# A change to a kernel

A Trainium2 kernel in raw Bass. Each change is traced through the code before it is run; then its result is given, and at the end why.

## The inputs

From the reference program:

~~~python
D_MODEL = 2048
BATCH = 1
SEQ = 256
DEPTH = 2
N_A_LAYERS = DEPTH // 2
N_B_LAYERS = DEPTH - N_A_LAYERS
RMS_EPS = 1e-6
E_A = D_MODEL
POOL_WINDOWS = (2, 4, 8, 16)
N_POOL_GROUPS = len(POOL_WINDOWS)
POOL_GROUP_DIM = E_A // N_POOL_GROUPS
HEAD_DIM = 128
HEADS_PER_GROUP = D_MODEL // HEAD_DIM
DILATED_PAIRS = ((128, 1), (512, 4), (2048, 16))
N_DIL_GROUPS = len(DILATED_PAIRS)
E_B = HEADS_PER_GROUP * HEAD_DIM
ROPE_THETA = 10000.0
NEG_INF = -1e30
N_A_LAYERS_2 = DEPTH // 2
N_B_LAYERS_2 = DEPTH - N_A_LAYERS_2
GM_WIDTH = 2 * D_MODEL
GM_GROUPS = 16
GM_GROUP_DIM = GM_WIDTH // GM_GROUPS
CHUNK = 128
N_HEADS = 16
QK_NOPE_DIM = 128
QK_ROPE_DIM = 64
V_HEAD_DIM = 128
Q_LORA_RANK = 512
KV_LORA_RANK = 512
ATTN_WIDTH = N_HEADS * V_HEAD_DIM
Q_BLOCK = 128
EPS = 1e-6
_drawn_inputs = setup_inputs
def setup_inputs(seed=0):
    out = dict(first_inputs(seed))
    for name, value in second_inputs(seed + 1).items():
        if name != "x":
            out[name + "_2"] = value
    return out
def setup_inputs(seed=0):
    import zlib
    import numpy as np
    out = dict(_drawn_inputs(seed))
    spreads = {}
    factors = {'norm_kv': 3.822,
     'norm_b': 3.725,
     'ada_b_2': 3.884,
     'norm_g_2': 8.0,
     'a_ln_g_2': 8.0,
     'a_ln_b_2': 8.0,
     'a_b_s_2': 3.958,
     'kv_ada_b_2': 8.0,
     'kv_norm_g_2': 8.0,
     'kv_g_kva_2': 23.758,
     'kv_g_kn_2': 24.285,
     'kv_g_kr_2': 27.996,
     'b_g_qa_2': 8.0,
     'b_g_qn_2': 26.569,
     'b_g_qr_2': 30.241}
    for name, (base, spread) in spreads.items():
        noise = np.random.default_rng([zlib.crc32(name.encode()), seed]).standard_normal(out[name].shape)
        drawn = base * np.exp(spread * noise) if base else spread * noise
        out[name] = __import__('jax').numpy.asarray(drawn.astype(out[name].dtype))
    for name, factor in factors.items():
        out[name] = (out[name] * factor).astype(out[name].dtype)
    return out
~~~

## The kernel

This version passes the check below. Parts that the changes do not touch are left out, as marked.

~~~python
from contextlib import ExitStack
import concourse.bass as bass
from concourse import mybir
ALU = mybir.AluOpType
ACT = mybir.ActivationFunctionType
AX_X = mybir.AxisListType.X
F32 = mybir.dt.float32
F32R = mybir.dt.float32r
P = 128
D = 2048
S = 256
NT = S // P
NB = 512
KC = D // P
CPU = 4
# ... lines 16 to 24 left out
PRODUCTS = [
    ("in_a", 8, NB, 4), ("grp", 4, NB, 1), ("out_a", 4, NB, 4), ("kv", 8, NB, 4),
# ... lines 27 to 40 left out
UNIT0 = starts([(name, n * u) for name, n, _, u in PRODUCTS])
# ... lines 42 to 84 left out
ADA0 = {"in_a": 0, "out_a": 4, "kv": 6, "in_b": 10, "out_b": 14, "in_v": 16, "in_uz": 20, "out_g": 28}
# ... lines 86 to 88 left out
VECTORS = [("norm_a", 16), ("scale_a", 16), ("norm_kv", 16), ("norm_b", 16),
# ... lines 90 to 99 left out
        self.eng, self.sem, self.base, self.n = eng, sem, 0, 0
# ... lines 101 to 125 left out
def build(nc, x, x_turned, units, ada_units, vectors, tables, masks, pools, rope_2, spatial, norm_row, c_row, ln_rows, g_kr, g_qr, out):
    with ExitStack() as ctx:
        def sb(name, shape, dt=F32):
            return ctx.enter_context(nc.sbuf_tensor(name, shape, dt))
        def sem(name):
            return ctx.enter_context(nc.semaphore(name))
        res = sb("res", [P, NT, D])
        side = sb("side", [P, NT, D])
        side_flat = side[:].rearrange("p t n -> p (t n)")
        xa = [sb("xa_hi", [P, KC, S], F32R), sb("xa_lo", [P, KC, S], F32R)]
        xb = [sb("xb_hi", [P, KC, S], F32R), sb("xb_lo", [P, KC, S], F32R)]
        raw = [sb(f"raw{i}", [P, CPU * NB]) for i in range(2)]
        w_hi = [sb(f"w_hi{i}", [P, CPU * NB], F32R) for i in range(2)]
# ... lines 139 to 146 left out
        xt = wide[:, KC * S:].rearrange("p (c s) -> p c s", c=KC)
# ... lines 148 to 164 left out
        silu_row = sb("silu_row", [P, D])
# ... lines 166 to 173 left out
        weighed = res
# ... lines 175 to 179 left out
        kr_twice = small[:, 512:768].rearrange("p (t n) -> p t n", t=NT)
        kr_t, squares = silu_row[:, 4 * S:5 * S], silu_row[:, 0:2 * NB].rearrange("p (t n) -> p t n", t=NT)
        def row_group(g):
            return (rbuf, ubuf)[g // 2 % 2][:, g % 2, :]
        def at_(a, start, n):
            return a[:, start:start + n] if isinstance(start, int) else a[:, bass.ds(start, n)]
        def v(name, c=0, n=1):
# ... lines 187 to 193 stand in the diff
        ws_in, g_in, stored = sem("ws_in"), sem("g_in"), sem("stored")
        row_in, row_read = sem("row_in"), sem("row_read")
        gain_ready, root_row = sem("gain_ready"), sem("root_row")
        weighted, squared = sem("weighted"), sem("squared")
        gated = sem("gated")
        last_added = sem("last_added")
        factor_ready, scaled = sem("factor_ready"), sem("scaled")
        inv_ready, xa_ready = sem("inv_ready"), sem("xa_ready")
        raw_in = [sem(f"raw_in{i}") for i in range(2)]
        hi_done, lo_done, half_used = sem("hi_done"), sem("lo_done"), sem("half_used")
# ... lines 204 to 216 left out
        c_in, c_ready, roped = sem("c_in"), sem("c_ready"), sem("roped")
# ... lines 218 to 231 left out
        def _(sp):
            def load_xt(i):
                a, b = X_PIECES[i]
                sp.dma_start(xt[:, a:b, :], x_turned[:, a:b, :]).then_inc(xt_in[i], 16)
# ... lines 236 to 238 left out
            def load_unit(n0, step=0, j=0):
                src = units[n0] if isinstance(j, int) else units[bass.ds(n0 + step * j, 1)].rearrange("u p n -> (u p) n")
                if n0 >= 2:
                    sp.wait_ge(lo_done, 2 * (n0 - 2) + 2 + 2 * step * j)
                sp.dma_start(raw[n0 % 2][:], src).then_inc(raw_in[n0 % 2], 16)
            def load_ada(m0, step=0, j=0):
                if m0 >= 2:
                    sp.wait_ge(ada_steps, m0 - 1 + step * j)
                src = ada_units[m0] if isinstance(j, int) else ada_units[bass.ds(m0 + step * j, 1)].rearrange("u p n -> (u p) n")
                sp.dma_start(ada_raw[m0 % 2][:], src).then_inc(ada_in[m0 % 2], 16)
            sp.dma_start(raw[0][:, HALF:], units[0][:, HALF:]).then_inc(raw_in[0], 16)
            load_unit(1)
            load_xt(3)
            load_xt(4)
            load_xt(5)
            load_unit(2)
            sp.dma_start(vec[:, KC:], vectors[:, KC:]).then_inc(vec_in, 16)
# ... lines 256 to 272 stand in the diff
                    load_ada(4 + i, 2, j)
            n0, m0 = UNIT0["grp"] + 4, 8 * ADA0["out_a"] + 2
            for n in range(4):
                load_unit(n0 + n)
                load_ada(m0 - 4 + n)
            sp.dma_start(mask[:], masks).then_inc(mask_in, 16)
            with Loop(sp, (UNIT0["in_b"] - UNIT0["out_a"]) // 2) as j:
                for i in range(2):
                    load_unit(UNIT0["out_a"] + 4 + i, 2, j)
                    load_ada(m0 + i, 2, j)
            n0, m0 = UNIT0["in_b"] + 4, 8 * ADA0["in_b"] + 2
            for j, table in enumerate(ADA_STEPS):
                for q in range(SET_UNITS if j < 4 else GATE_UNITS):
                    load_unit(n0)
                    n0 += 1
                    for _ in range(table.get(q, 0)):
                        load_ada(m0)
                        m0 += 1
            with Loop(sp, (UNIT0["out_g"] - UNIT0["out_b"]) // 2) as j:
                for i in range(2):
                    load_unit(n0 + i, 2, j)
                    load_ada(m0 + i, 2, j)
            n0, m0 = UNIT0["out_g"] + 4, 8 * ADA0["out_g"] + 2
            sp.dma_start(mask[:, 0:640], rope_2).then_inc(mask_in, 16)
            with Loop(sp, (ADA_UNITS - m0) // 2) as j:
                for i in range(2):
                    load_unit(n0 + i, 2, j)
                    load_ada(m0 + i, 2, j)
            n0 += ADA_UNITS - m0
            while n0 < UNIT0["dkv"]:
                load_unit(n0)
                n0 += 1
            while n0 < UNIT0["in_q"]:
                sp.wait_ge(lo_done, 2 * (n0 - 2) + 2)
                dst, src = (a.rearrange("p (i n) -> p i n", i=2)[:, :, 0:CPU // 2 * width(n0)] for a in (raw[n0 % 2][:], units[n0]))
                sp.dma_start(dst, src).then_inc(raw_in[n0 % 2], 16)
                n0 += 1
            with Loop(sp, (UNITS - n0) // 2) as j:
                for i in range(2):
                    load_unit(n0 + i, 2, j)
            assert (UNITS - n0) % 2 == 0 and (ADA_UNITS - m0) % 2 == 0
            for j in range(3):
                sp.wait_ge(res_ready, 8 + j + 1)
                sp.dma_start(out.rearrange("(t p) n -> p t n", p=P)[:, :, j * NB:(j + 1) * NB],
                             res[:, :, j * NB:(j + 1) * NB]).then_inc(stored, 16)
            for t in range(NT):
                sp.wait_ge(res_ready if t else last_added, 8 + 4 if t else 2)
                sp.dma_start(out[t * P:(t + 1) * P, 3 * NB:], res[:, t, 3 * NB:]).then_inc(stored, 16)
# ... lines 321 to 327 stand in the diff
            pool.wait_ge(squared, 2 * 4)
            pool.dma_start(rows[:], norm_row.to_broadcast([P, D])).then_inc(row_in, 16)
            with Loop(pool, 8) as j:
                pool.wait_ge(turned, TURN0["yg"])
                pool.wait_ge(ws_ready, 1 + j)
                pool.dma_start(ws_raw, spatial[bass.ds(j, 1)].rearrange("u p n -> (u p) n")).then_inc(ws_in, 16)
                pool.wait_ge(row_read, 4 + j)
                pool.dma_start(rows[:, 0:2 * NB], ln_rows[bass.ds(j, 1)].to_broadcast([P, 2 * NB])).then_inc(row_in, 16)
# ... lines 336 to 346 left out
        def _(pe):
# ... lines 348 to 353 left out
            def product(name, b, X, units_of=4, cols=NB, bs=0, us=0, j=0, first_group=None, chunk0=0, ahead=None,
                        qs=None, n0=None, then=None, b0=None, split=None, before=None, mid=None, by_tile=False, first=0, by_chunk=False, ahead_at=0):
                b0 = BLOCK0[name] + b if b0 is None else b0
                qs = range(units_of) if qs is None else qs
                n0 = UNIT0[name] + b * units_of if n0 is None else UNIT0[name] + n0
                ps = [banks[2 * (b0 % 2) + t] for t in range(NT)]
                if qs[0] == 0:
                    pe.wait_ge(bank_free[b0 % 2], 2 * (b0 // 2) + 2 + bs * j)
                for n, q in enumerate(qs, n0):
                    slot = n % 2
# ... lines 364 to 369 stand in the diff
                        c = CPU * q + cc
                        half, at = cc // 2, cc // 2 * HALF + cc % 2 * cols
                        if by_chunk and c < 2:
                            if t == 0:
                                pe.wait_ge(lo_done if c else first_lo_done, 1)
                        elif cc % 2 == 0 and t == 0:
                            pe.wait_ge(lo_done, 2 * n + half + 1 + 2 * us * j)
                        if by_chunk and t == 0:
                            pe.wait_ge(x_split, c + 1)
                        hi, lo = (w[slot][:, at:at + cols] for w in (w_hi, w_lo))
                        if ahead is not None and c % 2 == ahead_at and t == 0:
                            turn_ahead(*ahead, c // 2)
                        if first and c == 0 and t == 0:
                            pe.wait_ge(chunk_lo, first)
                        elif first_group is not None and (c % 2 == 0 or first and c == 1) and t == 0:
                            g = first_group + c // 2
                            if split is None:
                                pe.wait_ge(turn_free[g % 2], g // 2 + 2)
                            else:
# ... lines 389 to 394 stand in the diff
                            last.then_inc(half_used, 1)
                        elif by_tile and t == 0 and cc == CPU - 1:
                            last.then_inc(tile_done, 1)
                        if mid is not None and t == NT - 1:
                            mid(q, cc)
                    if then is not None:
                        then(n - n0)
# ... lines 402 to 433 left out
            def in_a(j, first):
                product("in_a", 0, xa, bs=2, us=8, j=j, by_chunk=first)
                product("in_a", 1, xa, bs=2, us=8, j=j)
                if first:
                    pe.wait_ge(pool_in, 16)
                    pe.wait_ge(tab_in, 16)
                pe.wait_ge(bank_free[BLOCK0["in_a"] % 2], 4 + 2 * j)
# ... lines 441 to 451 left out
            peeled(pe, 4, in_a)
# ... lines 453 to 465 left out
            def turn_residual(g):
                b0 = BLOCK0["out_a"] + g // 2
                pe.wait_ge(bank_free[b0 % 2], read_out(b0))
                turn(TURN0["xb"] + g, tiles(res, 2 * P * g))
# ... lines 470 to 473 left out
            for b in range(4):
                product("out_a", b, xa, first_group=None if b else TURN0["ya"],
                        then=turn_last_gated if b == 0 else lambda q: turn_residual(2 * b - 2 + q) if q < 2 else None)
            def kv(j, first):
                product("kv", 0, xb, bs=2, us=8, j=j, first_group=TURN0["xb"] if first else None,
                        then=turn_last_residual if first else None)
# ... lines 480 to 524 left out
            for j in range(4):
                for b in range(3):
                    product("in_b", 3 * j + b, xa, then=lambda q: set_step(j, 4 * b + q),
                            before=None if j or b else await_rows)
            for b in range(4):
                product("in_b", 12 + b, xa, then=lambda q: set_step(4, 4 * b + q))
# ... lines 531 to 535 left out
            def turn_sum(g):
                b0 = BLOCK0["out_b"] + g // 2
                pe.wait_ge(bank_free[b0 % 2], read_out(b0))
                turn(TURN0["xg"] + g, tiles(res, 2 * P * g))
# ... lines 540 to 543 left out
            def turn_by_tile(g0, src, at, ready, values):
                for i in range(2):
                    await_turn_bank(g0 + i)
                for t in range(NT):
                    pe.wait_ge(ready, values[t])
                    for i in range(2):
                        for cc in range(2):
                            cols = src[:, t, at + (2 * i + cc) * P:at + (2 * i + cc + 1) * P]
                            last = pe.transpose(turn_bank[(g0 + i) % 2][:, cc * S + t * P:cc * S + (t + 1) * P], cols, ident)
# ... lines 553 to 555 left out
            turn_by_tile(TURN0["xg"] + 6, res, 3 * NB, bank_free[b0 % 2], (read_out(b0) - 1, read_out(b0)))
# ... lines 557 to 561 left out
            def in_v(j, first):
                for i in range(2):
                    now = first and i == 0
                    product("in_v", i, xa, bs=2, us=8, j=j, first_group=TURN0["xg"] if now else None,
                            split=lambda g: g + 1, first=1 if now else 0)
            peeled(pe, 4, in_v)
            turn_gates("gate0")
            def in_uz(j, before):
                k0 = SMALL0["in_uz"]
                product("in_uz", 0, xa, bs=2, us=8, j=j)
# ... lines 572 to 576 left out
                product("in_uz", 1, xa, bs=2, us=8, j=j)
# ... lines 578 to 590 left out
            for half, X in enumerate((xb, xa)):
                g0 = TURN0["yg"] + 8 * half
                for b in range(4):
                    last = half and b == 3
                    product("out_g", 4 * half + b, X, first_group=None if b else g0, qs=range(3) if last else None,
                            n0=None)
                    if last:
                        product("out_g", 7, X, qs=(3,), n0=4 * 7 + 3, by_tile=True)
# ... lines 599 to 605 left out
            for b in range(2):
                product("dkv", b, xb, cols=288, first_group=None if b else TURN0["xq"],
                        ahead=None if b else (TURN0["xq"], side), ahead_at=1, split=lambda g: 8 + g + 1, first=0 if b else 2)
            product("in_q", 0, xa, first_group=0, split=lambda g: 16 + g + 1)
# ... lines 610 to 622 left out
            product("in_q", 1, xa, then=latents)
# ... lines 624 to 638 left out
            for i in range(2):
                product("uq", i, xb, units_of=1, cols=2 * QW, chunk0=CQ0, b0=Z_BLOCK0 + i)
# ... lines 641 to 685 left out
            def z_uq(j, before):
                for h in range(2):
                    product("z_uq", None, xa, b0=Z_BLOCK0 + 2, bs=2, us=6, j=j, qs=(2 * h, 2 * h + 1), n0=3 * h,
                            mid=first_queries if before is None else None,
                            then=lambda q: latent_step(3 * h + q, j, before))
                    product("z_uq", None, xb, units_of=1, cols=2 * QW, chunk0=CQ0, b0=UQ_BLOCK0 + 2 + 2 * h, bs=4, us=6,
# ... lines 692 to 713 left out
        def _(act):
            steps = Chain(act, act_steps)
            def hi_half(n0, i, us=0, j=0):
# ... lines 717 to 720 left out
                act.activation(half_of(w_hi, n0, i), half_of(raw, n0, i), ACT.Copy).then_inc(hi_done, 1)
            def split_hi(n0, us=0, j=0):
                if n0 >= UNITS:
                    return
                for i in range(2):
                    hi_half(n0, i, us, j)
            def after(name, b, bs=0, us=0, j=0, units_of=4, skip=0):
                n0 = UNIT0[name] + b * units_of
                for q in range(skip, units_of):
                    split_hi(n0 + 2 + q, us, j)
                act.wait_ge(half_used, 2 * (n0 + units_of) + 2 * us * j)
                b0 = BLOCK0[name] + b
                return b0 % 2, [banks[2 * (b0 % 2) + t] for t in range(NT)]
            def only_split(name, b, us=0, j=0, units_of=4, skip=0):
                n0 = UNIT0[name] + b * units_of
                for q in range(skip, units_of):
                    split_hi(n0 + 2 + q, us, j)
# ... lines 738 to 762 left out
            def residual_rms(most, most_value, whole, value):
                act.wait_ge(most, most_value)
                junk = side[:, 1, :]
                for t in range(NT):
                    steps.did(act.activation(junk[:, 0:3 * NB], res[:, t, 0:3 * NB], ACT.Square, scale=float(D) ** -0.5,
# ... lines 768 to 772 left out
                for t in range(NT):
                    steps.did(act.activation(junk[:, 3 * NB:], res[:, t, 3 * NB:], ACT.Square,
# ... lines 775 to 790 left out
            def chunk(X, c):
                return X[0][:, c, :] if isinstance(c, int) else X[0][:, bass.ds(c, 1), :].rearrange("p c s -> p (c s)")
            def first_hi(i):
                act.wait_ge(first_in[i], 16)
                at = slice(i * NB, (i + 1) * NB)
                act.activation(w_hi[0][:, at], raw[0][:, at], ACT.Copy).then_inc(hi_done if i else first_hi_done, 1)
            def split_turned(unit, groups):
                for g in range(8):
                    groups(g)
                    if g == 5:
                        split_hi(unit + 2)
                    elif g == 7:
                        split_hi(unit + 3)
            act.dma_start(raw[0][:, 0:NB], units[0][:, 0:NB]).then_inc(first_in[0], 16)
            act.dma_start(vec[:, 0:KC], vectors[:, 0:KC]).then_inc(gain_in, 16)
            act.dma_start(raw[0][:, NB:HALF], units[0][:, NB:HALF]).then_inc(first_in[1], 16)
            act.wait_ge(bank_free[0], 1)
            act.activation(stat[:, 87:88], stat[:, 72:73], ACT.Copy)
            def turned_hi(c):
                act.wait_ge(xt_in[X_PIECE_OF[c]], 16)
# ... lines 811 to 817 stand in the diff
                    act.wait_ge(raw_in[0], 16)
                    hi_half(0, 1)
                    hi_half(1, 0)
                elif c % 2:
# ... lines 822 to 837 stand in the diff
                    act.wait_ge(turned, TURN0["pool"] + 2 * j)
                else:
# ... lines 840 to 846 stand in the diff
                for i in range(2):
                    hi_of(TURN0["pool"] + i, lambda cc: chunk(xb, 4 * j + 2 * i + cc), gs=2, j=j)
            peeled(act, 4, in_a, steps)
            for j in range(4):
                only_split("grp", j, units_of=1)
                if j:
                    for i in range(2):
                        g = 2 * (j - 1) + i
                        hi_of(TURN0["ya"] + g, lambda cc: chunk(xa, 2 * g + cc), lambda cc: v("scale_a", 2 * g + cc))
# ... lines 856 to 861 left out
            def sum_block(b):
                b0 = BLOCK0["out_a"] + b
                act.wait_ge(bank_free[b0 % 2], read_out(b0))
                for t in range(NT):
                    steps.did(act.activation(wide[:, (2 * b + t) * NB:(2 * b + t + 1) * NB], res[:, t, b * NB:(b + 1) * NB], ACT.Square,
                                             accum_out=block_sums[:, t, b:b + 1]))
            for b in range(4):
                for q in range(4):
                    split_hi(UNIT0["out_a"] + 4 * b + q + 2)
                    if b == 0 and q == 0:
                        for g in (6, 7):
                            hi_of(TURN0["ya"] + g, lambda cc: chunk(xa, 2 * g + cc), lambda cc: v("scale_a", 2 * g + cc))
# ... lines 874 to 877 left out
            split_hi(UNIT0["kv"] + 2)
# ... lines 879 to 886 left out
            split_hi(UNIT0["kv"] + 3)
            act.dma_start(held, res[:]).then_inc(spilled, 16)
            def kv(j, first):
                only_split("kv", 0, 8, j, skip=2 * first)
                par, ps = after("kv", 1, us=8, j=j)
                act.wait_ge(inv_ready, 2)
                for t in range(NT):
                    act.activation(at_(values[:, t, :], NB * j, NB), ps[t][:], ACT.Copy, scale=stat[:, 4 + t:5 + t])\
                        .then_inc(bank_free[par], 1)
                for i in range(2):
                    for cc in range(2):
                        c = 4 * j + 2 * i + cc
                        last = act.activation(chunk(xa, c), at_(side_flat, c * S, S), ACT.Copy,
# ... lines 900 to 909 left out
            def take_gate(b):
# ... lines 911 to 913 left out
                par = (GATE_BLOCK0 + b) % 2
                for t in range(NT):
                    act.activation(rbuf[:, t, :], banks[2 * par + t][:], ACT.Silu, scale=stat[:, 4 + t:5 + t])                        .then_inc(bank_free[par], 1)
# ... lines 917 to 946 left out
            def square_plain(b):
                b0 = BLOCK0["out_b"] + b
                act.wait_ge(bank_free[b0 % 2], read_out(b0))
                for t in range(NT):
                    steps.did(act.activation(ubuf[:, t, :], res[:, t, b * NB:(b + 1) * NB], ACT.Square,
# ... lines 952 to 961 left out
            for q in range(16):
                if q == 0:
                    act.wait_ge(gated, 4)
                    act.dma_start(res[:], held).then_inc(reloaded, 16)
                elif q == 4:
                    act.wait_ge(gain_ready, 1)
                if q < 15:
                    split_hi(UNIT0["out_b"] + q + 2)
# ... lines 970 to 996 left out
            for g in range(8):
                act.wait_ge(scaled, g + 1)
                for cc in range(2):
                    c = 2 * g + cc
                    last = act.activation(chunk(xa, c), row_group(g)[:, cc * S:(cc + 1) * S], ACT.Identity,
# ... lines 1002 to 1007 left out
                if g in (3, 5):
                    split_hi(UNIT0["in_v"] + 2 + (g - 3) // 2)
# ... lines 1010 to 1026 left out
            def in_v(j, first):
                for b in range(2):
                    par, ps = after("in_v", b, us=8, j=j, skip=2 * first * (b == 0))
                    for t in range(NT):
                        act.activation(at_(vmix[:, t, :], 2 * NB * j + b * NB, NB), ps[t][:], ACT.Gelu_apprx_tanh)\
                            .then_inc(bank_free[par], 1)
# ... lines 1033 to 1040 left out
            def in_uz(j, before):
                par, ps = after("in_uz", 0, us=8, j=j)
                k = SMALL0["in_uz"] + 1
                act.wait_ge(small_free[k % 2], small_read(k) - 1 + j)
                for t in range(NT):
                    act.activation(ubuf[:, t, :], ps[t][:], ACT.Gelu_apprx_tanh).then_inc(bank_free[par], 1)
# ... lines 1047 to 1049 left out
                par, ps = after("in_uz", 1, us=8, j=j)
                for t in range(NT):
                    act.activation(rbuf[:, t, :], ps[t][:], ACT.Silu).then_inc(bank_free[par], 1)
# ... lines 1053 to 1058 left out
            for half in range(2):
                for b in range(4):
                    n0 = UNIT0["out_g"] + 16 * half + 4 * b
                    for q in range(3 if half and b == 3 else 4):
                        split_hi(n0 + 2 + q)
                        if half == 1 and b and q == 1:
                            act.wait_ge(res_ready, 4 + b)
                            for t in range(NT):
                                steps.did(act.activation(ubuf[:, t, :], res[:, t, (b - 1) * NB:b * NB], ACT.Square,
                                                         accum_out=block_sums[:, t, b - 1:b]))
                    if half == 0:
                        for i in range(2):
                            g = 8 + 2 * b + i
                            hi_of(TURN0["yg"] + g, lambda cc: chunk(xa, 2 * (g - 8) + cc))
# ... lines 1073 to 1079 left out
            for t in range(NT):
                act.wait_ge(res_ready if t else last_added, 8 if t else 1)
                steps.did(act.activation(ubuf[:, t, :], res[:, t, 3 * NB:], ACT.Square, accum_out=stat[:, 68 + t:69 + t]))
# ... lines 1083 to 1085 left out
                if t == 0:
                    split_hi(UNIT0["dkv"] + 1)
# ... lines 1088 to 1090 left out
            for g in range(8):
# ... lines 1092 to 1095 left out
                if g in (3, 5):
                    split_hi(UNIT0["dkv"] + 2 + (g - 3) // 2)
# ... lines 1098 to 1101 left out
            for q in range(4):
                split_hi(n0 + q)
                late_modulated(q)
                if q == 1:
                    act.wait_ge(half_used, 2 * n0)
                    par, ps = BLOCK0["dkv"] % 2, [banks[2 * (BLOCK0["dkv"] % 2) + t] for t in range(NT)]
                    for t in range(NT):
                        act.activation(ubuf[:, t, 0:288], ps[t][:, 0:288], ACT.Copy).then_inc(bank_free[par], 1)
            act.wait_ge(mod_ready, ADA_BLOCKS)
            for q in range(2):
                split_hi(UNIT0["in_q"] + q)
                late_modulated(4 + q)
            act.wait_ge(half_used, 2 * UNIT0["in_q"])
            par = (BLOCK0["dkv"] + 1) % 2
            ps = [banks[2 * par + t] for t in range(NT)]
            for t in range(NT):
                steps.did(act.activation(ubuf[:, t, 288:NB], ps[t][:, 0:224], ACT.Copy))
                act.activation(small[:, t * RD:(t + 1) * RD], ps[t][:, 224:288], ACT.Copy).then_inc(bank_free[par], 1)
# ... lines 1120 to 1125 left out
            for q in range(2):
                split_hi(UNIT0["in_q"] + 2 + q)
                late_modulated(6 + q)
            par, ps = after("in_q", 0, skip=2)
            act.wait_ge(rows_split, 8 + 8)
            for t in range(NT):
                steps.did(act.activation(rbuf[:, t, :], ps[t][:], ACT.Copy))
                act.activation(junk[t], ps[t][:], ACT.Square, accum_out=stat[:, 18 + t:19 + t]).then_inc(bank_free[par], 1)
            act.wait_ge(bank_free[par], 2 * (BLOCK0["in_q"] // 2) + 4)
# ... lines 1135 to 1139 left out
            for q in range(3):
                split_hi(UNIT0["in_q"] + 4 + 2 + q)
# ... lines 1142 to 1145 left out
            split_hi(UNIT0["in_q"] + 4 + 2 + 3)
            def take_gates(b0, n, at, bs=0, us=0, j=0):
                act.wait_ge(half_used, 2 * n + 2 * us * j)
                for t in range(NT):
                    act.activation(at_(side[:, t, :], at, NB), banks[2 * (b0 % 2) + t][:], ACT.Silu)\
# ... lines 1151 to 1153 left out
            def ukv(b, j):
                par, ps = after("ukv", b, us=2, j=j, units_of=1)
                for t in range(NT):
                    src = ps[t][:].rearrange("p (h k n) -> p h k n", h=2, k=2)
# ... lines 1158 to 1162 left out
                    act.activation(rbuf[:, t, b * S:(b + 1) * S].rearrange("p (h n) -> p h n", h=2),
                                   src[:, :, 0, :], ACT.Copy).then_inc(bank_free[par], 1)
                b0 = BLOCK0["ukv"] + b
                act.wait_ge(bank_free[par], 2 * (b0 // 2) + 4 + 2 * j)
# ... lines 1167 to 1186 left out
            def queries(b0, n, freed, bs=0, us=0, gs=0, j=0):
                act.wait_ge(half_used, 2 * (n + 1) + 2 * us * j)
                act.wait_ge(turned, freed + gs * j)
                par = b0 % 2
                for t in range(NT):
                    src = banks[2 * par + t][:, 0:2 * QW].rearrange("p (h n) -> p h n", h=2)
                    steps.did(act.activation(rbuf[:, t, 0:2 * P].rearrange("p (h n) -> p h n", h=2),
                                             src[:, :, 0:P], ACT.Copy))
                    act.activation(rbuf[:, t, 2 * P:2 * P + 2 * RD].rearrange("p (h n) -> p h n", h=2),
                                   src[:, :, P:QW], ACT.Copy).then_inc(bank_free[par], 1)
                act.wait_ge(bank_free[par], read_out(b0) + bs * j)
# ... lines 1198 to 1215 left out
            def latent_step(q, n0, j, before, queried):
# ... lines 1217 to 1224 left out
                split_hi(n0 + q + 2, 6 if queried else 0, j)
# ... lines 1226 to 1241 left out
            split_hi(UNIT0["uq"] + 2)
            copy_keys(1, 3)
            queries(Z_BLOCK0, UNIT0["uq"], g0)
            split_hi(UNIT0["uq"] + 3)
# ... lines 1246 to 1254 left out
            for b in range(4):
                if b < 2:
                    split_hi(UNIT0["out_q"] + 8 + b)
# ... lines 1258 to 1260 left out
        def _(dve):
            steps = Chain(dve, dve_steps)
            def lo_half(n0, i, us=0, j=0):
                dve.wait_ge(hi_done, 2 * n0 + i + 1 + 2 * us * j)
                dve.tensor_tensor(half_of(w_lo, n0, i), half_of(raw, n0, i), half_of(w_hi, n0, i), ALU.subtract)\
                    .then_inc(lo_done, 1)
            def split_lo(n0, us=0, j=0):
                if n0 >= UNITS:
                    return
                for i in range(2):
                    lo_half(n0, i, us, j)
            def add_ada(m0, ms=0, j=0):
                dve.wait_ge(ada_in[m0 % 2], 16 * (m0 // 2 + 1) + 8 * ms * j)
                c = m0 % 8 // 2
                if m0 % 2 or m0 < 0:
                    dve.wait_ge(ada_steps, m0 + ms * j)
                elif m0 >= 8 or not isinstance(j, int):
                    dve.wait_ge(mod_ready, m0 // 8 + ms // 8 * j)
                dve.tensor_tensor_reduce(out=ada_raw[m0 % 2][:], in0=ada_raw[m0 % 2][:],
                                         in1=silu_row[:, m0 % 2 * 2 * NB:(m0 % 2 + 1) * 2 * NB], scale=1.0,
                                         scalar=ada_acc[:, c:c + 1] if m0 % 2 else 0.0, op0=ALU.mult, op1=ALU.add,
                                         accum_out=ada_acc[:, c:c + 1]).then_inc(ada_steps, 1)
            def splits(name, b, us=0, j=0, units_of=4, ada=None, ms=8, then=None, skip=0):
                n0 = UNIT0[name] + b * units_of
                for q in range(skip, units_of):
                    split_lo(n0 + 2 + q, us, j)
                    if ada is not None:
                        add_ada(ada + q, ms, j)
                    if then is not None and q in then:
                        then[q]()
            def after(name, b, us=0, j=0, units_of=4, ada=None, ms=8, then=None, skip=0):
                splits(name, b, us, j, units_of, ada, ms, then, skip)
                n0 = UNIT0[name] + b * units_of
                dve.wait_ge(half_used, 2 * (n0 + units_of) + 2 * us * j)
                b0 = BLOCK0[name] + b
                return b0 % 2, [banks[2 * (b0 % 2) + t] for t in range(NT)]
# ... lines 1297 to 1301 left out
            def chunk(X, i, c):
                return X[i][:, c, :] if isinstance(c, int) else X[i][:, bass.ds(c, 1), :].rearrange("p c s -> p (c s)")
            def lo_of(g0, X, c0, hi_count, scale=None, shift=None, free=True, gs=0, hs=0, j=0):
                dve.wait_ge(hi_turned, hi_count + hs * j)
                if shift is not None:
                    for cc in range(2):
                        steps.did(dve.tensor_scalar(tmp[:, cc * S:(cc + 1) * S], chunk(X, 0, c0 + cc), -1.0, shift(cc),
                                                    ALU.mult, ALU.add))
                    steps.wait()
                for cc in range(2):
                    src, hi, lo = turn_bank[g0 % 2][:, cc * S:(cc + 1) * S], chunk(X, 0, c0 + cc), chunk(X, 1, c0 + cc)
# ... lines 1313 to 1337 left out
            def residual_rows(n_rms):
                for t in range(NT):
# ... lines 1340 to 1342 left out
                    dve.tensor_scalar(side[:, t, 0:NB], res[:, t, 0:NB], stat[:, 4 + t:5 + t], None, ALU.mult)\
                        .then_inc(rows_begun, 1)
            def more_rows(b):
                at = slice(b * NB, (b + 1) * NB)
                for t in range(NT):
                    dve.tensor_scalar(side[:, t, at], res[:, t, at], stat[:, 4 + t:5 + t], None, ALU.mult).then_inc(rows_begun, 1)
            def rope(ps, b0, bs=0, j=0, pieces=tuple((t, at) for t in range(NT) for at in (0, S))):
                free = bank_free[b0 % 2]
                h2 = HD // 2
                for t, at in pieces:
                    src, dst = ps[t][:, at:at + S], rbuf[:, t, at:at + S]
# ... lines 1354 to 1372 left out
            def add_gated(b0, gates, blocks, at):
# ... lines 1374 to 1380 left out
                for t in range(NT):
                    cols = at_(res[:, t, :], at, NB)
                    last = dve.tensor_tensor(cols, cols, rbuf[:, t, :], ALU.add)
                last.then_inc(res_ready, 1)
            def add_last_out():
                n0, m0, b0 = UNIT0["out_g"] + 28, 8 * ADA0["out_g"] + 28, BLOCK0["out_g"] + 7
                for q in range(3):
                    split_lo(n0 + 2 + q)
                    add_ada(m0 + q)
                dve.wait_ge(res_ready, 7)
                for t in range(NT):
# ... lines 1392 to 1395 left out
                    dve.tensor_tensor(res[:, t, 3 * NB:], res[:, t, 3 * NB:], rbuf[:, t, :], ALU.add)\
                        .then_inc(res_ready if t else last_added, 1)
            def add_out(half, b):
# ... lines 1399 to 1402 left out
                after("out_g", n, ada=8 * ADA0["out_g"] + 4 * n, then={3: lambda: take_ada(ADA0["out_g"] + n // 2)} if n % 2 else None)
# ... lines 1404 to 1408 left out
            def first_lo(i):
                dve.wait_ge(hi_done if i else first_hi_done, 1)
                at = slice(i * NB, (i + 1) * NB)
                dve.tensor_tensor(w_lo[0][:, at], raw[0][:, at], w_hi[0][:, at], ALU.subtract)\
                    .then_inc(lo_done if i else first_lo_done, 1)
            def split_turned(stage, groups, unit=0):
                for g in range(8):
                    groups(g)
                    if g in (5, 7):
                        q = (g - 5) // 2
                        split_lo(UNIT0[stage] + unit + 2 + q)
            def turned_lo(c):
                dve.wait_ge(x_hi, c + 1)
# ... lines 1422 to 1427 stand in the diff
                    first_lo(c)
                elif c == 3:
                    lo_half(0, 1)
                    lo_half(1, 0)
                elif c % 2:
                    lo_half((c + 1) // 4, (c + 1) // 2 % 2)
            lo_half(UNIT0["in_a"] + 4, 1)
# ... lines 1435 to 1447 stand in the diff
            peeled(dve, 4, in_a, steps)
            for j in range(4):
                par, ps = after("grp", j, units_of=1, ada=8 * ADA0["out_a"] - 4 + j,
                                then={0: lambda: take_ada(ADA0["out_a"] - 1)} if j == 3 else None)
                if j >= 2:
                    dve.wait_ge(turned, TURN0["ya"] + 2 * (j - 1))
                y = ubuf if j % 2 else rbuf
                for t in range(NT):
                    dve.tensor_tensor(y[:, t, :], ps[t][:], side[:, t, j * NB:(j + 1) * NB], ALU.mult)\
                        .then_inc(bank_free[par], 1)
                if j:
                    for g in (2 * j - 2, 2 * j - 1):
                        lo_of(TURN0["ya"] + g, xa, 2 * g, HI0["ya"] + g + 1, lambda cc: v("scale_a", 2 * g + cc))
            def lo_residual(g):
                lo_of(TURN0["xb"] + g, xb, 2 * g, HI0["xb"] + g + 1, lambda cc: v("norm_kv", 2 * g + cc))
            def add_block_a(b):
                b0 = BLOCK0["out_a"] + b
                dve.wait_ge(half_used, 2 * (UNIT0["out_a"] + 4 * b + 4))
                for t in range(NT):
                    at = slice(b * NB, (b + 1) * NB)
                    dve.tensor_tensor(res[:, t, at], res[:, t, at], banks[2 * (b0 % 2) + t][:], ALU.add)\
                        .then_inc(bank_free[b0 % 2], 1)
            n0, m0 = UNIT0["out_a"] + 2, 8 * ADA0["out_a"]
            for b in range(4):
                for q in range(4):
                    if b == 3 and q == 3:
                        add_block_a(b)
                    split_lo(n0 + 4 * b + q)
                    if b == 0 and q == 0:
                        for g in (6, 7):
                            lo_of(TURN0["ya"] + g, xa, 2 * g, HI0["ya"] + g + 1, lambda cc: v("scale_a", 2 * g + cc))
                    add_ada(m0 + 4 * b + q)
                    if b % 2 and q == 3:
                        take_ada(ADA0["out_a"] + b // 2, 0)
# ... lines 1482 to 1485 left out
            for q in range(2):
                split_lo(n0 + 16 + q)
                add_ada(m0 + 16 + q)
# ... lines 1489 to 1498 left out
            def kv(j, first):
                par, ps = after("kv", 0, us=8, j=j, ada=8 * ADA0["kv"], skip=2 * first)
                dve.wait_ge(turned, TURN0["k"] + 2 * j)
                rope(ps, BLOCK0["kv"], 2, j, ((0, 0), (0, S)))
                splits("kv", 1, 8, j, ada=8 * ADA0["kv"] + 4,
                       then={0: lambda: rope(ps, BLOCK0["kv"], 2, j, ((1, 0), (1, S))),
                             3: lambda: take_ada(ADA0["kv"], j=j)})
                for i in range(2):
                    dve.wait_ge(hi_turned, HI0["xb"] + 8 + i + 1 + 2 * j)
                    for cc in range(2):
                        c = 4 * j + 2 * i + cc
                        last = dve.scalar_tensor_tensor(out=chunk(xa, 1, c), in0=at_(side_flat, c * S, S),
                                                        scalar=at_(vec, VEC0["norm_b"] + c, 1), in1=chunk(xa, 0, c),
# ... lines 1512 to 1517 left out
            def mask_scores(k):
                ps = [small_bank[(k + i) % 2] for i in range(3)]
                for i, (dst, src, m) in enumerate((
                        (soft0.rearrange("p (g n) -> p g n", g=DIL), ps[0][:, 0:384].rearrange("p (g n) -> p g n", g=DIL), diagonal),
                        (ubuf_flat[:, 0:512], ps[1][:], mask[:, 0:512]),
                        (ubuf_flat[:, 512:768], ps[2][:, 0:256], mask[:, 512:768]))):
# ... lines 1524 to 1564 left out
            def set_step(j, q, m):
# ... lines 1566 to 1599 left out
                for i in range(ADA_STEPS[j].get(q, 0)):
                    add_ada(m + i)
                    if (m + i) % 8 == 7:
                        take_ada((m + i) // 8)
            m0 = 8 * ADA0["in_b"]
# ... lines 1605 to 1613 left out
            def add_tile(b, t):
                b0 = BLOCK0["out_b"] + b
                dst = res[:, t, b * NB:(b + 1) * NB]
# ... lines 1617 to 1620 left out
            def weigh_tile(b, t):
# ... lines 1622 to 1626 left out
                dve.tensor_tensor(rbuf[:, t, :], res[:, t, b * NB:(b + 1) * NB], rows[:, b * NB:(b + 1) * NB], ALU.mult)\
                    .then_inc(weighted, 1)
            n0, m0 = UNIT0["out_b"], 8 * ADA0["out_b"]
            for q in range(16):
# ... lines 1631 to 1635 left out
                if q != 15:
                    split_lo(n0 + 2 + q)
                    if q == 1:
                        split_heads(3)
                    add_ada(m0 + q)
                if q == 7:
                    take_ada(ADA0["out_b"])
# ... lines 1643 to 1668 left out
            def lo_group(g):
                for cc in range(2):
# ... lines 1671 to 1675 left out
                    last = dve.scalar_tensor_tensor(out=chunk(xa, 1, c), in0=row_group(g)[:, cc * S:(cc + 1) * S],
                                                    scalar=mod[:, MOD0["shift0"] + c:MOD0["shift0"] + c + 1],
                                                    in1=chunk(xa, 0, c), op0=ALU.add, op1=ALU.subtract)
# ... lines 1679 to 1686 left out
            for g in range(8):
# ... lines 1688 to 1692 left out
                if g in (3, 5):
                    n = (g - 3) // 2
                    split_lo(UNIT0["in_v"] + 2 + n)
                    add_ada(m0 + 15 + n)
                    if n == 0:
                        take_ada(ADA0["out_b"] + 1)
            add_ada(m0 + 17)
            def split_rows(X, c, n):
                if n == 0:
                    for cc in range(2):
                        dve.wait_ge(rows_out if cc else chunk_hi, 1 if cc else 2)
                        src = rbuf[:, 0, cc * S:(cc + 1) * S]
                        steps.did(dve.tensor_copy(X[0][:, c + cc, :], src))
                        steps.wait()
                        dve.tensor_tensor(X[1][:, c + cc, :], src, X[0][:, c + cc, :], ALU.subtract)\
# ... lines 1708 to 1711 left out
                hi, lo = (X[i][:, c:c + 2, :].rearrange("p c s -> p (c s)") for i in range(2))
# ... lines 1713 to 1715 left out
            def in_v(j, first):
                if first:
# ... lines 1718 to 1721 left out
                for b in range(2):
                    par, ps = after("in_v", b, us=8, j=j, ada=8 * ADA0["in_v"] + 4 * b, skip=2 * first * (b == 0),
                                    then={3: lambda: take_ada(ADA0["in_v"], j=j)} if b else None)
                    dve.wait_ge(bank_free[par], read_out(BLOCK0["in_v"] + b) + 2 * j)
# ... lines 1726 to 1728 left out
                for t in range(NT):
                    cols = at_(res[:, t, :], NB * j, NB)
                    last = dve.scalar_tensor_tensor(out=cols, in0=cols, scalar=stat[:, 84 + t:85 + t], in1=at_(rows, NB * j, NB),
# ... lines 1732 to 1744 left out
            def in_uz(j, before, last_half):
                k0 = SMALL0["in_uz"]
                cols = bass.ds(NB * j, NB)
                par, ps = after("in_uz", 0, us=8, j=j, ada=8 * ADA0["in_uz"])
# ... lines 1749 to 1753 left out
                for t in range(NT):
                    steps.did(dve.tensor_scalar(vmix[:, t, cols], vmix[:, t, cols], stat[:, 62 + t:63 + t],
# ... lines 1756 to 1758 left out
                for t in range(NT):
                    last = dve.tensor_tensor(vmix[:, t, cols], vmix[:, t, cols], rows[:, 0:NB], ALU.mult)
                steps.did(last)
                steps.wait()
                for t in range(NT):
                    last = dve.tensor_tensor(vmix[:, t, cols], vmix[:, t, cols], rows[:, NB:2 * NB], ALU.add)
# ... lines 1765 to 1999 left out
def kernel(**inputs):
# ... lines 2001 to 2038 left out
    ada = [w.reshape(2, D // 2, -1, P).transpose(2, 0, 3, 1).reshape(-1, P, D // 2)
# ... lines 2040 to 2062 left out
~~~

## The check

Each version is built for the chip and then run in the instruction-level simulator with its race detector on. The run must end, and the outputs must be finite and agree with the reference within bounds. A version can fail by a data race, a semaphore race, a deadlock, NaN or inf, wrong values, a read of memory that it has not written, or a refusal by the build. The simulator fills memory that was never written with NaN and refuses most reads of bytes that still belong to an earlier tile. The race detector takes semaphore waits and drains, with what follows from them, as order. Queue order serves between TensorE's matmuls and transposes, except in the row-tile case below; on another engine it does not order a compute instruction's write after an earlier compute instruction's read, whatever the distance. It also counts as data races, when nothing orders them, two engines on one PSUM bank and 32-partition quadrant, reads included; two matmuls from different row tiles of one tiling mode into one bank and quadrant; and two Pool instructions in which different Q7 cores both read or both write the same 16 partitions, the cores being counted from each operand's start partition. A wait on an engine's compute instruction covers its earlier compute instructions. Most reads of SBUF or PSUM bytes last written under another tensor's name are refused, padding included.

## Change 1, to the kernel above

~~~diff
--- before.py
+++ after.py
@@ -187,7 +187,7 @@
             return vec[:, VEC0[name] + c:VEC0[name] + c + n]
         banks = [ctx.enter_context(nc.psum_tensor(f"bank{i}", [P, NB], F32)) for i in range(8)]
         turn_bank, small_bank = banks[4:6], banks[6:8]
-        x_in, x_hi, x_split = sem("x_in"), sem("x_hi"), sem("x_split")
+        x_in, x_hi, x_split = [sem(f"x_in{t}") for t in range(NT)], sem("x_hi"), sem("x_split")
         xt_in, first_in = [sem(f"xt_in{i}") for i in range(len(X_PIECES))], [sem(f"first_in{i}") for i in range(2)]
         gain_in, first_hi_done, first_lo_done = sem("gain_in"), sem("first_hi_done"), sem("first_lo_done")
         tab_in, vec_in, mask_in, pool_in = (sem(n) for n in ("tab_in", "vec_in", "mask_in", "pool_in"))
@@ -256,17 +256,17 @@
             load_unit(3)
             sp.dma_start(tab[:], tables).then_inc(tab_in, 16)
             load_unit(4)
-            sp.dma_start(res[:], x.rearrange("(t p) n -> p t n", p=P)).then_inc(x_in, 16)
-            load_unit(5)
+            for t in range(NT):
+                load_unit(5 + t)
+                sp.dma_start(res[:, t, :], x[t * P:(t + 1) * P, :]).then_inc(x_in[t], 16)
+            load_unit(7)
             sp.dma_start(pool_tab, pools).then_inc(pool_in, 16)
-            load_unit(6)
+            load_unit(8)
             for m in range(2):
                 load_ada(m)
-            load_unit(7)
-            load_unit(8)
-            load_ada(2)
             load_unit(9)
-            load_ada(3)
+            for m in range(2, 4):
+                load_ada(m)
             with Loop(sp, UNIT0["grp"] // 2 - 3) as j:
                 for i in range(2):
                     load_unit(10 + i, 2, j)
@@ -321,7 +321,7 @@
             sp.wait_ge(stored, 5 * 16)
         @block.gpsimd
         def _(pool):
-            pool.wait_ge(lo_done, 4)
+            pool.wait_ge(lo_done, 2 * 7 + 1)
             pool.dma_start(silu_row[:], c_row.to_broadcast([P, D])).then_inc(c_in, 16)
             pool.wait_ge(roped, 1)
             pool.dma_start(rows[:], norm_row.to_broadcast([P, D])).then_inc(row_in, 16)
@@ -364,6 +364,11 @@
                     if before is not None:
                         before(q)
                     order = [(cc, t) for cc in range(CPU) for t in range(NT)]
+                    if by_chunk and q == 0:
+                        pe.wait_ge(x_hi, 1)
+                        pe.wait_ge(first_hi_done, 1)
+                        for t in range(NT):
+                            pe.matmul(ps[t][:, 0:cols], X[0][:, 0, t * P:(t + 1) * P], w_hi[0][:, 0:cols], start=True, stop=False)
                     if by_tile:
                         order.sort(key=lambda ct: ct[1])
                     for cc, t in order:
@@ -389,6 +394,8 @@
                                 pe.wait_ge(rows_split, split(c // 2))
                         xh, xl = (X[i][:, chunk0 + c, t * P:(t + 1) * P] for i in range(2))
                         for k, (l, r) in enumerate(((xh, hi), (xh, lo), (xl, hi))):
+                            if by_chunk and c == k == 0:
+                                continue
                             last = pe.matmul(ps[t][:, 0:cols], l, r, start=c == 0 and k == 0,
                                              stop=c == CPU * units_of - 1 and k == 2)
                         if t == NT - 1 and cc % 2:
@@ -811,7 +818,8 @@
                 act.activation(xa[0][:, c, :], xt[:, c, :], ACT.Copy, scale=v("norm_a", c)).then_inc(x_hi, 1)
             act.wait_ge(gain_in, 16)
             for c in range(KC):
-                turned_hi(c)
+                if c:
+                    turned_hi(c)
                 if c < 2:
                     first_hi(c)
                 elif c == 3:
@@ -822,16 +830,16 @@
                     hi_half((c + 1) // 4, (c + 1) // 2 % 2)
             hi_half(UNIT0["in_a"] + 4, 1)
             act.wait_ge(vec_in, 16)
-            act.wait_ge(c_in, 16)
-            act.activation(silu_row[:], silu_row[:], ACT.Silu).then_inc(c_ready, 1)
             split_hi(UNIT0["in_a"] + 5)
-            act.wait_ge(x_in, 16)
             for t in range(NT):
+                act.wait_ge(x_in[t], 16)
                 steps.did(act.activation(side[:, t, :], res[:, t, :], ACT.Square, accum_out=stat[:, t:t + 1]))
+                if t == 0:
+                    split_hi(UNIT0["in_a"] + 6)
+                    split_hi(UNIT0["in_a"] + 7)
             act.wait_ge(tab_in, 16)
             steps.wait()
             act.activation(stat[:, 2:4], stat[:, 0:2], ACT.Sqrt, scale=1.0 / D, bias=eps).then_inc(rms_ready, 1)
-            split_hi(UNIT0["in_a"] + 6)
             def in_a(j, first):
                 par, ps = after("in_a", 0, us=8, j=j, skip=4 * first)
                 if not first:
@@ -840,7 +848,12 @@
                     act.wait_ge(inv_ready, 1)
                 for t in range(NT):
                     act.activation(ubuf[:, t, :], ps[t][:], ACT.Copy, scale=stat[:, 4 + t:5 + t]).then_inc(bank_free[par], 1)
-                par, ps = after("in_a", 1, us=8, j=j, skip=first)
+                if first:
+                    split_hi(UNIT0["in_a"] + 8)
+                    act.wait_ge(c_in, 16)
+                    act.activation(silu_row[:], silu_row[:], ACT.Silu).then_inc(c_ready, 1)
+                    split_hi(UNIT0["in_a"] + 9)
+                par, ps = after("in_a", 1, us=8, j=j, skip=4 * first)
                 for t in range(NT):
                     act.activation(at_(side[:, t, :], NB * j, NB), ps[t][:], ACT.Silu, scale=stat[:, 4 + t:5 + t])\
                         .then_inc(bank_free[par], 1)
@@ -1422,6 +1435,8 @@
                 dve.scalar_tensor_tensor(out=xa[1][:, c, :], in0=xt[:, c, :], scalar=v("norm_a", c), in1=xa[0][:, c, :],
                                          op0=ALU.mult, op1=ALU.subtract).then_inc(x_split, 1)
             dve.wait_ge(gain_in, 16)
+            dve.wait_ge(xt_in[0], 16)
+            dve.tensor_scalar(xa[0][:, 0, :], xt[:, 0, :], v("norm_a", 0), None, ALU.mult).then_inc(x_hi, 1)
             for c in range(KC):
                 turned_lo(c)
                 if c < 2:
@@ -1435,13 +1450,19 @@
             dve.wait_ge(vec_in, 16)
             split_lo(UNIT0["in_a"] + 5)
             split_lo(UNIT0["in_a"] + 6)
+            split_lo(UNIT0["in_a"] + 7)
             dve.wait_ge(rms_ready, 1)
             dve.reciprocal(stat[:, 4:6], stat[:, 2:4]).then_inc(inv_ready, 1)
-            dve.wait_ge(c_ready, 1)
-            add_ada(0)
             def in_a(j, first):
-                for b in range(2):
-                    splits("in_a", b, 8, j, ada=8 * ADA0["in_a"] + 4 * b - 4, skip=first * (1 if b else 4),
+                if first:
+                    for i in range(2):
+                        split_lo(UNIT0["in_a"] + 8 + i)
+                        if i == 0:
+                            dve.wait_ge(c_ready, 1)
+                        for m in range(2):
+                            add_ada(2 * i + m)
+                for b in range(0 if not first else 2, 2):
+                    splits("in_a", b, 8, j, ada=8 * ADA0["in_a"] + 4 * b - 4,
                            then=None if b else {3: lambda: take_ada(ADA0["in_a"], j=j - 1)})
                 for i in range(2):
                     lo_of(TURN0["pool"] + i, xb, 4 * j + 2 * i, HI0["pool"] + i + 1, gs=2, hs=2, j=j)
~~~

### Trace

1. The hunks in order:
 - `x_in` becomes two semaphores, one per row tile.
 - SP: `res` is loaded as two tile DMAs. Loads of units 5 to 9 and ada units 0 to 3 are reordered.
 - Pool: the DMA into `silu_row` waits for `lo_done` 15 instead of 4.
 - PE: in the first `in_a` product, the hi×hi matmuls of chunk 0 go ahead of the loop, behind `x_hi` 1 and `first_hi_done` 1. The loop skips that term.
 - ACT: `turned_hi(0)` is dropped. The Silu of `silu_row` moves into `in_a`, and splits of units 6 and 7 follow the square of tile 0.
 - ACT `in_a`: units 8 and 9 are split around the Silu, with `skip=4*first`.
 - DVE: chunk 0 of `xa[0]` is written by a `tensor_scalar` that increments `x_hi`.
 - DVE: unit 7 is split before `rms_ready`. Units 8 and 9 and `add_ada(0..3)` form the first trip.

2. Tile loads of `res`. `x[t * P:(t + 1) * P, :]` is [128, 2048], as is `res[:, t, :]`, the same bytes as before. Each DMA has its own semaphore, and ACT waits for `x_in[t]` 16 before squaring tile t. `rms_ready` follows both squares through `steps.wait()`, so later readers behind it are covered. Uses of `x_in` in omitted lines cannot be judged.

3. SP order against `lo_done`. `load_unit(n)` waits for 2n-2: unit 5 for 8, unit 6 for 10, unit 7 for 12, unit 8 for 14, unit 9 for 16. The DVE chunk loop gives unit 0 half 0 through `first_lo(1)` (count 1), then `lo_half(0,1)` and `lo_half(1,0)` at c=3. It goes on at c=5, 7, 9, 11, 13 and 15 to (4,0), and `lo_half(4,1)` makes 10. `split_lo` of 5, 6 and 7 gives 12, 14 and 16. Unit 7 is loaded once unit 5 is split, and unit 9 once unit 7 is split. Nothing here waits on a later item.

4. Does ACT block before `rms_ready`? Its order is unit 5, wait `x_in[0]`, square, units 6 and 7, wait `x_in[1]`, square. SP issues tile 0 after unit 5 and tile 1 after unit 6. Unit 7 needs `lo_done` 12, which DVE reaches with `split_lo(5)`. The slots of `w_hi` are freed by PE: unit 7 overwrites unit 5's slot, and PE uses unit 5 in block 1. Block 1 starts on `bank_free[1]` 2, the initial credit (2*(1//2)+2), so it does not need block 0 evacuated. The exact wait of `hi_half` is left out, but a slot-reuse wait closes this way.

5. Ada traffic. SP issues ada 0 and 1 after unit 8, then unit 9, then ada 2 behind `ada_steps` 1 and ada 3 behind 2. DVE splits unit 8 and waits for `c_ready`. `add_ada(0)` waits for `ada_in[0]` 16 and `add_ada(1)` for `ada_steps` 1. After unit 9, `add_ada(2)` waits for `ada_in[0]` 32 and `add_ada(3)` for `ada_in[1]` 32 and `ada_steps` 3. ACT reaches the Silu after unit 8, whose slot needs unit 6 used. The Pool DMA needs only `lo_done` 15, produced by `split_lo(7)`. No cycle appears. The old first trip split 7, 8, 9 and added 1, 2, 3 after an earlier 0, so the totals agree: ten units and four ada units before the dynamic trips. For later trips `range(0, 2)` is the old loop.

6. ACT first trip. `after("in_a", 0, skip=4)` splits nothing and waits for `half_used` 8. Units 8 and 9 follow explicitly, and `after("in_a", 1, skip=4)` splits nothing and waits for 16. The old `skip=first` gave 7, 8 and 9, and unit 7 now stands earlier. The counts match.

7. PE early matmuls. The block's bank wait for `qs[0] == 0` comes first. Each tile's bank gets one `start=True` matmul of chunk 0 hi×hi, then the loop adds (xh, lo) and (xl, hi) with `start` false, because `c == k == 0` is skipped. PSUM order between TensorE matmuls is program order, by the Trainium skill's page on the TensorEngine. `w_hi[0][:, 0:cols]` equals `first_hi(0)`'s 0:NB, guarded by `first_hi_done`. The sum stays correct if `xa[0][:, 0, :]` is ready.

8. Who meets `pe.wait_ge(x_hi, 1)`? There are now two producers:
 - DVE: `wait_ge(gain_in, 16)`, `wait_ge(xt_in[0], 16)`, then `tensor_scalar(xa[0][:, 0, :], ...).then_inc(x_hi, 1)`.
 - ACT: `wait_ge(gain_in, 16)`, no `turned_hi(0)`, `first_hi(0)` behind `first_in[0]`, then `turned_hi(1)`, which waits only for `xt_in[X_PIECE_OF[1]]` and increments `x_hi` for chunk 1.

 Does anything hold ACT's first increment behind DVE's? The body of `turned_hi` is fully printed: one wait on `xt_in` and the activation. `first_hi` waits on a DMA alone. The earlier `bank_free[0]` wait asks for an initial credit, and the printed `x_hi` producer on DVE is not linked to it. PE, which waits on `x_hi`, signals nothing that `turned_hi(1)` takes. So the two increments are unordered. Whether chunk 1 shares piece 0 affects timing only, since `X_PIECE_OF` still names a DMA that does not depend on DVE.

9. Consequence. A value of 1 can mean "chunk 0 written by DVE" or "chunk 1 written by ACT". If ACT comes first, PE passes with `first_hi_done` already set and reads chunk 0 of `xa[0]` while DVE may still be writing it. The same ambiguity strikes DVE's `turned_lo(0)`: `dve.wait_ge(x_hi, c + 1)` with c=0 can be met by ACT's chunk 1, and the next instruction reads `xa[0][:, 0, :]`, which DVE just wrote. The Trainium skill's VectorE page says the DRAIN does not make a same-engine read-after-write safe, so the wait was needed for exactly that.

10. Are the higher counts sound? For c ≥ 1, `x_hi` ≥ c+1 needs DVE's one and ACT's c increments, since ACT's own total up to chunk c is c. If DVE's is late, though, ACT's chunks 1 to c+1 also give c+1 for c below 15, which still includes chunk c. So chunk c itself is covered there, and the fault sits at the wait for 1. `turned_lo(c)` comes later on DVE and is unharmed for c ≥ 1.

11. Operand legality of the new instruction: SBUF fp32 in, a [P, 1] vector scalar from `vec`, fp32r out, like the neighbouring `scalar_tensor_tensor`. `vec[:, 0:KC]` is covered by `gain_in` and `xt` by `xt_in[0]` if chunk 0 lies in piece 0, as the piece order suggests. This gives no refusal.

12. Weighing. The loads, splits and ada chain close. The one fault is `x_hi`, incremented by DVE and ACT with no order between them, while waits for 1 on PE and DVE can be met by either. That ambiguity exists on every schedule. The stale read of chunk 0, a data race, shows as such only when ACT's increment arrives first. The forecast is a semaphore race on `x_hi`, with the data race on `xa[0][:, 0, :]` as the second candidate.

Verdict before the run: it fails with a semaphore race (chance of passing: 7 in 100).

### Result

The version failed with a semaphore race.

~~~text
SemaphoreRace: DVE (I-12240) waits for semaphore $102 x_hi >= 1, which can be met by DVE (I-12238) (incremented it to 1) and also by Activation (I-9278) (incremented it to 2): on hardware the wait may pass after either.
~~~

## Trying a fix

Steps 8 and 9 found this fault: DVE's wait for `x_hi` 1 (I-12240) can be met by DVE's I-12238 or Activation's I-9278. A repair must order ACT's first increment, from `turned_hi(1)`, after DVE's; a wait there leaves every count unchanged.

~~~diff
--- before.py
+++ after.py
@@ -820,4 +820,6 @@
             for c in range(KC):
                 if c:
+                    if c == 1:
+                        act.wait_ge(x_hi, 1)
                     turned_hi(c)
                 if c < 2:
~~~

ACT's increments now follow DVE's, so the waits for 1 on DVE and PE can be met only by chunk 0, and each higher count names one ACT chunk. DVE's `tensor_scalar` needs only `gain_in` and `xt_in[0]`, so the new wait closes no cycle; `first_hi(0)` stays ahead of it. What remains is a second fault hidden by the first, likely in left-out uses of `x_in` or `silu_row`. Chance of passing: 85 in 100.

The patched version passed the check.

The run confirms the cause. The patch cures the fault: ACT's `x_hi` increments now follow DVE's. It gives up an overlap, since `turned_hi(1)` now waits for DVE's write of chunk 0. A wait before the chunk loop would also serve, but would hold `first_hi(0)` back too. The try's word "must" was too strong: a semaphore of its own for DVE's write of chunk 0, with PE's and DVE's waits for chunk 0 moved to it and the counts for chunks 1 to 15 lowered by one, would also separate the two producers. The feared second fault did not show; that doubt was marked as resting on left-out lines. The patched version was not run on a chip.

## Why change 1 failed

The message shows a wait that can be met by an increment it did not count. Such an increment is safe when it is ordered after the wait, and also when it is ordered after the increments that the wait counted. It races only when it is ordered after neither, as ACT's increment for chunk 1 was here. Before the change ACT alone raised `x_hi`, once per chunk in order, so a count named a chunk.

A chip could be harmed (not run): PE may read chunk 0 unfinished, and DVE may read its own write stale.

The trace in hindsight. The forecast was right. Step 8 decided it by listing both producers of `x_hi`, and step 9 named the DVE wait that the message reports.

A false claim stands in step 10: "`x_hi` ≥ c+1 needs DVE's one and ACT's c increments". In the failing version ACT's chunks 1 and 2 already reach 2 without DVE's. The same step's next sentence gives this other route, and its conclusion that chunk c is covered holds. That conclusion clears only the data: by the rule the wait for 2 can also be met by an increment that it did not count, so placing the fault at the wait for 1 alone was too narrow.

Step 4 rests on the unprinted slot wait in `hi_half`, as does step 5, and steps 4 and 8 on an unprinted initial credit for `bank_free`. The patched version keeps the reordered loads, splits and ada chain unchanged and passed, which settles the doubts of steps 4 and 5 for the check. The message settles that of step 8, since it reports that either increment can meet the wait.

To carry over. When one item of a counted series moves to another engine, list every engine that increments that semaphore and ask of each wait, the lowest count first, whether an increment that it does not count can help to meet it while ordered neither after the wait nor after the increments that it counts.
